# RMS-norm feature sums moved from TensorE accumulation to running VectorE adds, across the prologue, mixer and dense stages

A Trainium2 kernel in raw Bass, reviewed for correctness before it was run.

## The reference

~~~python
import math
import jax, jax.numpy as jnp
from jax import lax
import numpy as np
D_MODEL = 1024
BATCH = 1
SEQ = 256
DEPTH = 2
DEC_BATCH = 8
DEC_SEQ = 4
PAST_LEN = 1024
PAGE_SIZE = 128
HG_HEADS = 4
HG_DIM = 128
HG_WIDTH = HG_HEADS * HG_DIM
SSM_HEADS = 8
SSM_HEAD_DIM = 64
SSM_WIDTH = SSM_HEADS * SSM_HEAD_DIM
SSM_GROUPS = 2
SSM_STATE = 128
SSM_CONV = 4
SSM_CONV_DIM = SSM_WIDTH + 2 * SSM_GROUPS * SSM_STATE
ATT_WINDOWS = (128, 512, 2048)
ATT_DILATIONS = (1, 4, 16)
ATT_N_GROUPS = 3
ATT_HEADS = 4
ATT_HEAD_DIM = 64
ATT_WIDTH = ATT_HEADS * ATT_HEAD_DIM
ATT_KEYS = 128
ATT_BLOCK = 128
ATT_SCALE = ATT_HEAD_DIM ** -0.5
SCAN_CHUNK = 64
OFF_HG = 0
OFF_SSM = OFF_HG + 4 * HG_WIDTH
OFF_ATT = OFF_SSM + SSM_WIDTH + SSM_CONV_DIM + SSM_HEADS
OFF_GATE = OFF_ATT + ATT_N_GROUPS * 3 * ATT_WIDTH
N_IN = OFF_GATE + 3 * D_MODEL
D_FF = 11 * D_MODEL // 4
N_EXPERTS = 8
TOP_K = 2
D_FF_EXPERT = 7 * D_MODEL // 2
N_DENSE = (DEPTH + 1) // 2
N_MOE = DEPTH // 2
EPS = 1e-6
kernel_name = 'hybrid_hgrn2_ssd_dilated_decoder_step'
def rms_norm(x, gain):
    xf = x.astype(jnp.float32)
    y = xf * lax.rsqrt(jnp.mean(xf * xf, axis=-1, keepdims=True) + EPS)
    return (y * gain.astype(jnp.float32)).astype(x.dtype)
def _pad_time(a, pad):
    return jnp.pad(a, [(0, 0), (0, pad)] + [(0, 0)] * (a.ndim - 2))
def _to_chunks(a, c):
    b, l = a.shape[:2]
    return jnp.moveaxis(a.reshape((b, l // c, c) + a.shape[2:]), 1, 0)
def _from_chunks(a):
    n, b, c = a.shape[:3]
    return jnp.moveaxis(a, 0, 1).reshape((b, n * c) + a.shape[3:])
def hgrn2_recurrence(q, k, logf, v, s0):
    L = q.shape[1]
    c = min(SCAN_CHUNK, L)
    pad = (-L) % c
    qs, ks, fs, vs = [_to_chunks(_pad_time(a.astype(jnp.float32), pad), c) for a in (q, k, logf, v)]
    causal = jnp.tril(jnp.ones((c, c), dtype=bool))
    def step(S, inp):
        qc, kc, fc, vc = inp
        G = jnp.cumsum(fc, axis=1)
        rel = jnp.where(causal[None, :, :, None, None], G[:, :, None] - G[:, None, :], -jnp.inf)
        attn = jnp.einsum('bthd,bshd,btshd->bhts', qc, kc, jnp.exp(rel))
        o = (jnp.einsum('bhts,bshv->bthv', attn, vc)
             + jnp.einsum('bthd,bhdv->bthv', qc * jnp.exp(G), S))
        g_last = G[:, -1]
        k_dec = kc * jnp.exp(g_last[:, None] - G)
        S = jnp.exp(g_last)[..., None] * S + jnp.einsum('bshd,bshv->bhdv', k_dec, vc)
        return S, o
    S, o = lax.scan(step, s0.astype(jnp.float32), (qs, ks, fs, vs))
    return _from_chunks(o)[:, :L], S
def ssd_recurrence(x, dt, a, bm, cm, h0):
    b, L, H, P = x.shape
    G, N = bm.shape[2], bm.shape[3]
    R = H // G
    c = min(SCAN_CHUNK, L)
    pad = (-L) % c
    x = x.reshape(b, L, G, R, P)
    dt = dt.reshape(b, L, G, R)
    xs, dts, bs, cs = [_to_chunks(_pad_time(t.astype(jnp.float32), pad), c) for t in (x, dt, bm, cm)]
    la = a.astype(jnp.float32).reshape(G, R)
    causal = jnp.tril(jnp.ones((c, c), dtype=bool))
    def step(h, inp):
        xc, dtc, bc, cc = inp
        cum = jnp.cumsum(dtc * la, axis=1)
        rel = jnp.where(causal[None, :, :, None, None], cum[:, :, None] - cum[:, None, :], -jnp.inf)
        cb = jnp.einsum('btgn,bsgn->btsg', cc, bc)
        w = cb[..., None] * jnp.exp(rel) * dtc[:, None]
        y = jnp.einsum('btsgr,bsgrp->btgrp', w, xc)
        y = y + jnp.einsum('btgn,bgrpn->btgrp', cc, h) * jnp.exp(cum)[..., None]
        c_last = cum[:, -1]
        w_in = jnp.exp(c_last[:, None] - cum) * dtc
        h = jnp.exp(c_last)[..., None, None] * h + jnp.einsum('bsgrp,bsgn,bsgr->bgrpn', xc, bc, w_in)
        return h, y
    h, y = lax.scan(step, h0.astype(jnp.float32).reshape(b, G, R, P, N), (xs, dts, bs, cs))
    y = _from_chunks(y)[:, :L].reshape(b, L, H, P)
    return y, h.reshape(b, H, P, N)
def causal_dwconv(prefix, u, w, bias):
    L = u.shape[1]
    full = jnp.concatenate([prefix.astype(u.dtype), u], axis=1)
    y = bias
    for j in range(SSM_CONV):
        y = y + full[:, j:j + L] * w[j]
    return y, full[:, -(SSM_CONV - 1):]
def dilated_attention_prompt(q, k, v, dil):
    b, L, H, D = q.shape
    M = L // dil
    P = min(ATT_BLOCK, M)
    Mp = -(-M // P) * P
    nb = Mp // P
    def classes(a):
        return jnp.pad(a.reshape(b, M, dil, H, D), ((0, 0), (0, Mp - M), (0, 0), (0, 0), (0, 0)))
    def band(a):
        ap = jnp.pad(a, ((0, 0), (P, 0), (0, 0), (0, 0), (0, 0)))
        prev = ap[:, :Mp].reshape(b, nb, P, dil, H, D)
        cur = ap[:, P:].reshape(b, nb, P, dil, H, D)
        return jnp.concatenate([prev, cur], axis=2)
    qb = classes(q).reshape(b, nb, P, dil, H, D)
    kb = band(classes(k))
    vb = band(classes(v)).astype(jnp.float32)
    s = jnp.einsum('bnqrhd,bnkrhd->bnrhqk', qb, kb, preferred_element_type=jnp.float32) * ATT_SCALE
    iq = jnp.arange(P)[:, None]
    ik = jnp.arange(2 * P)[None, :]
    dist = P + iq - ik
    blk = jnp.arange(nb)[:, None, None]
    valid = (dist >= 0) & (dist <= ATT_KEYS) & (blk * P - P + ik >= 0)
    s = jnp.where(valid[None, :, None, None], s, -jnp.inf)
    m = jnp.max(s, axis=-1, keepdims=True)
    p = jnp.exp(s - m)
    den = jnp.sum(p, axis=-1, keepdims=True)
    o = jnp.einsum('bnrhqk,bnkrhd->bnqrhd', p, vb) / jnp.transpose(den, (0, 1, 4, 2, 3, 5))
    lse = jnp.transpose((m + jnp.log(den))[..., 0], (0, 1, 4, 2, 3))
    o = o.reshape(b, Mp, dil, H, D)[:, :M].reshape(b, L, H, D)
    lse = lse.reshape(b, Mp, dil, H)[:, :M].reshape(b, L, H)
    return o, lse
def dilated_attention_sample(q, k, v, buf, dil):
    wb, S = buf.shape[1], q.shape[1]
    keys = jnp.concatenate([buf[:, :, 0].astype(k.dtype), k], axis=1)
    vals = jnp.concatenate([buf[:, :, 1].astype(v.dtype), v], axis=1)
    idx = wb + jnp.arange(S)[:, None] - dil * jnp.arange(ATT_KEYS + 1)[None, :]
    valid = idx >= 0
    idx = jnp.maximum(idx, 0)
    kg = keys[:, idx]
    vg = vals[:, idx].astype(jnp.float32)
    s = jnp.einsum('bshd,bsjhd->bshj', q, kg, preferred_element_type=jnp.float32) * ATT_SCALE
    s = jnp.where(valid[None, :, None, :], s, -jnp.inf)
    m = jnp.max(s, axis=-1, keepdims=True)
    p = jnp.exp(s - m)
    den = jnp.sum(p, axis=-1, keepdims=True)
    o = jnp.einsum('bshj,bsjhd->bshd', p, vg) / den
    return o, (m + jnp.log(den))[..., 0]
def token_mixers(h, lb, w_in, hg_norm, conv_w, conv_b, dt_bias, a_log, d_skip, ssm_norm,
                 q_norm, k_norm, w_out_hg, w_out_ssm, w_out_att, w_o,
                 hg_s0, ssm_h0, conv_prefix, kv_bufs):
    b, L, _ = h.shape
    proj = h @ w_in
    hq, hf, hi, hg = jnp.split(proj[..., OFF_HG:OFF_SSM], 4, axis=-1)
    heads = lambda t: t.reshape(b, L, HG_HEADS, HG_DIM)
    fgate = lb + (1.0 - lb) * jax.nn.sigmoid(hf.astype(jnp.float32))
    o_hg, s_hg = hgrn2_recurrence(heads(jax.nn.silu(hq)), heads(1.0 - fgate),
                                  heads(jnp.log(fgate)), heads(hi), hg_s0)
    y_hg = (rms_norm(o_hg, hg_norm) * jax.nn.silu(heads(hg).astype(jnp.float32)))
    y_hg = y_hg.reshape(b, L, HG_WIDTH).astype(h.dtype)
    ssm = proj[..., OFF_SSM:OFF_ATT]
    z = ssm[..., :SSM_WIDTH]
    xbc = ssm[..., SSM_WIDTH:SSM_WIDTH + SSM_CONV_DIM]
    dt_raw = ssm[..., SSM_WIDTH + SSM_CONV_DIM:]
    xbc_c, conv_state = causal_dwconv(conv_prefix, xbc, conv_w, conv_b)
    xbc_c = jax.nn.silu(xbc_c)
    gn = SSM_GROUPS * SSM_STATE
    xs = xbc_c[..., :SSM_WIDTH].reshape(b, L, SSM_HEADS, SSM_HEAD_DIM)
    bm = xbc_c[..., SSM_WIDTH:SSM_WIDTH + gn].reshape(b, L, SSM_GROUPS, SSM_STATE)
    cm = xbc_c[..., SSM_WIDTH + gn:].reshape(b, L, SSM_GROUPS, SSM_STATE)
    dt = jax.nn.softplus(dt_raw.astype(jnp.float32) + dt_bias.astype(jnp.float32))
    a = -jnp.exp(a_log.astype(jnp.float32))
    y, s_ssm = ssd_recurrence(xs, dt, a, bm, cm, ssm_h0)
    y = y + d_skip.astype(jnp.float32)[:, None] * xs.astype(jnp.float32)
    y_ssm = rms_norm(y.reshape(b, L, SSM_WIDTH) * jax.nn.silu(z.astype(jnp.float32)), ssm_norm)
    y_ssm = y_ssm.astype(h.dtype)
    att = proj[..., OFF_ATT:OFF_GATE].reshape(b, L, ATT_N_GROUPS, 3, ATT_HEADS, ATT_HEAD_DIM)
    outs, lses, new_kv = [], [], []
    for g in range(ATT_N_GROUPS):
        qg = rms_norm(att[:, :, g, 0], q_norm[g])
        kg = rms_norm(att[:, :, g, 1], k_norm[g])
        vg = att[:, :, g, 2]
        if kv_bufs is None:
            o, lse = dilated_attention_prompt(qg, kg, vg, ATT_DILATIONS[g])
            keep = min(ATT_WINDOWS[g], L)
            new_kv.append(jnp.stack([kg, vg], axis=2)[:, L - keep:])
        else:
            o, lse = dilated_attention_sample(qg, kg, vg, kv_bufs[g], ATT_DILATIONS[g])
            new_kv.append(jnp.stack([kg, vg], axis=2))
        outs.append(o)
        lses.append(lse)
    wts = jax.nn.softmax(jnp.stack(lses), axis=0)
    y_att = jnp.sum(wts[..., None] * jnp.stack(outs), axis=0)
    y_att = y_att.reshape(b, L, ATT_WIDTH).astype(h.dtype)
    gates = jax.nn.sigmoid(proj[..., OFF_GATE:].astype(jnp.float32)).reshape(b, L, 3, D_MODEL)
    mixed = (gates[:, :, 0] * (y_hg @ w_out_hg)
             + gates[:, :, 1] * (y_ssm @ w_out_ssm)
             + gates[:, :, 2] * (y_att @ w_out_att))
    out = mixed.astype(h.dtype) @ w_o
    return out, (s_hg, s_ssm, conv_state, new_kv[0], new_kv[1], new_kv[2])
def swiglu(h, w_up, w_down):
    g, u = jnp.split(h @ w_up, 2, axis=-1)
    return (jax.nn.silu(g) * u) @ w_down
def moe_swiglu(h, w_router, w_up, w_down):
    logits = jnp.einsum('bld,de->ble', h, w_router, preferred_element_type=jnp.float32)
    top_v, top_i = lax.top_k(logits, TOP_K)
    top_w = jax.nn.softmax(top_v, axis=-1)
    combine = jnp.sum(top_w[..., None] * jax.nn.one_hot(top_i, N_EXPERTS, dtype=jnp.float32), axis=-2)
    out = jnp.zeros(h.shape, jnp.float32)
    for e in range(N_EXPERTS):
        out = out + combine[..., e:e + 1] * swiglu(h, w_up[e], w_down[e])
    return out.astype(h.dtype)
def setup_inputs(seed: int = 0) -> dict:
    key = jax.random.key(seed)
    ks = iter(jax.random.split(key, 40))
    f32 = jnp.float32
    nrm = lambda shape, scale: scale * jax.random.normal(next(ks), shape, f32)
    gain = lambda shape: 1.0 + 0.02 * jax.random.normal(next(ks), shape, f32)
    kv_shape = lambda w: (DEPTH, DEC_BATCH, min(w, PAST_LEN), 2, ATT_HEADS, ATT_HEAD_DIM)
    dt0 = jnp.exp(jax.random.uniform(next(ks), (DEPTH, SSM_HEADS), f32, math.log(1e-3), math.log(0.1)))
    dt_bias = dt0 + jnp.log(-jnp.expm1(-dt0))
    a_log = jnp.log(jax.random.uniform(next(ks), (DEPTH, SSM_HEADS), f32, 1.0, 16.0))
    return {
        'x_prompt': nrm((BATCH, SEQ, D_MODEL), 1.0),
        'x_sample': nrm((DEC_BATCH, DEC_SEQ, D_MODEL), 1.0),
        'state_hgrn': nrm((DEPTH, DEC_BATCH, HG_HEADS, HG_DIM, HG_DIM), 0.5),
        'state_ssm': nrm((DEPTH, DEC_BATCH, SSM_HEADS, SSM_HEAD_DIM, SSM_STATE), 0.3),
        'state_conv': nrm((DEPTH, DEC_BATCH, SSM_CONV - 1, SSM_CONV_DIM), 1.0),
        'cache_kv_w128': nrm(kv_shape(ATT_WINDOWS[0]), 1.0),
        'cache_kv_w512': nrm(kv_shape(ATT_WINDOWS[1]), 1.0),
        'cache_kv_w2048': nrm(kv_shape(ATT_WINDOWS[2]), 1.0),
        'w_in': nrm((DEPTH, D_MODEL, N_IN), D_MODEL ** -0.5),
        'mix_norm': gain((DEPTH, D_MODEL)),
        'hgrn_lb_logits': nrm((DEPTH, HG_WIDTH), 1.0),
        'hgrn_norm': gain((DEPTH, HG_DIM)),
        'ssm_conv_w': nrm((DEPTH, SSM_CONV, SSM_CONV_DIM), SSM_CONV ** -0.5),
        'ssm_conv_b': nrm((DEPTH, SSM_CONV_DIM), 0.02),
        'ssm_dt_bias': dt_bias,
        'ssm_a_log': a_log,
        'ssm_d': gain((DEPTH, SSM_HEADS)),
        'ssm_norm': gain((DEPTH, SSM_WIDTH)),
        'att_q_norm': gain((DEPTH, ATT_N_GROUPS, ATT_HEAD_DIM)),
        'att_k_norm': gain((DEPTH, ATT_N_GROUPS, ATT_HEAD_DIM)),
        'w_out_hgrn': nrm((DEPTH, HG_WIDTH, D_MODEL), HG_WIDTH ** -0.5),
        'w_out_ssm': nrm((DEPTH, SSM_WIDTH, D_MODEL), SSM_WIDTH ** -0.5),
        'w_out_att': nrm((DEPTH, ATT_WIDTH, D_MODEL), ATT_WIDTH ** -0.5),
        'w_o': nrm((DEPTH, D_MODEL, D_MODEL), D_MODEL ** -0.5),
        'ffn_norm': gain((DEPTH, D_MODEL)),
        'w_ffn_up': nrm((N_DENSE, D_MODEL, 2 * D_FF), D_MODEL ** -0.5),
        'w_ffn_down': nrm((N_DENSE, D_FF, D_MODEL), D_FF ** -0.5),
        'w_router': nrm((N_MOE, D_MODEL, N_EXPERTS), D_MODEL ** -0.5),
        'w_moe_up': nrm((N_MOE, N_EXPERTS, D_MODEL, 2 * D_FF_EXPERT), D_MODEL ** -0.5),
        'w_moe_down': nrm((N_MOE, N_EXPERTS, D_FF_EXPERT, D_MODEL), D_FF_EXPERT ** -0.5),
    }
def reference(x_prompt, x_sample, state_hgrn, state_ssm, state_conv, cache_kv_w128, cache_kv_w512,
              cache_kv_w2048, w_in, mix_norm, hgrn_lb_logits, hgrn_norm, ssm_conv_w, ssm_conv_b,
              ssm_dt_bias, ssm_a_log, ssm_d, ssm_norm, att_q_norm, att_k_norm, w_out_hgrn, w_out_ssm,
              w_out_att, w_o, ffn_norm, w_ffn_up, w_ffn_down, w_router, w_moe_up, w_moe_down):
    lb_soft = jax.nn.softmax(hgrn_lb_logits.astype(jnp.float32), axis=0)
    lb_table = jnp.cumsum(lb_soft, axis=0) - lb_soft[0]
    def run(x, layer_state):
        new_states = []
        for l in range(DEPTH):
            hg_s0, ssm_h0, conv_prefix, kv_bufs = layer_state(l, x.shape[0], x.dtype)
            h = rms_norm(x, mix_norm[l])
            mix_out, st = token_mixers(h, lb_table[l], w_in[l], hgrn_norm[l], ssm_conv_w[l], ssm_conv_b[l],
                                       ssm_dt_bias[l], ssm_a_log[l], ssm_d[l], ssm_norm[l],
                                       att_q_norm[l], att_k_norm[l], w_out_hgrn[l], w_out_ssm[l],
                                       w_out_att[l], w_o[l], hg_s0, ssm_h0, conv_prefix, kv_bufs)
            x = x + mix_out
            h = rms_norm(x, ffn_norm[l])
            if l % 2 == 0:
                x = x + swiglu(h, w_ffn_up[l // 2], w_ffn_down[l // 2])
            else:
                x = x + moe_swiglu(h, w_router[l // 2], w_moe_up[l // 2], w_moe_down[l // 2])
            new_states.append(st)
        return x, [jnp.stack(f) for f in zip(*new_states)]
    def fresh_state(l, b, dtype):
        return (jnp.zeros((b, HG_HEADS, HG_DIM, HG_DIM), jnp.float32),
                jnp.zeros((b, SSM_HEADS, SSM_HEAD_DIM, SSM_STATE), jnp.float32),
                jnp.zeros((b, SSM_CONV - 1, SSM_CONV_DIM), dtype),
                None)
    def cached_state(l, b, dtype):
        return (state_hgrn[l], state_ssm[l], state_conv[l],
                (cache_kv_w128[l], cache_kv_w512[l], cache_kv_w2048[l]))
    y_prompt, (p_hgrn, p_ssm, p_conv, p_kv128, p_kv512, p_kv2048) = run(x_prompt, fresh_state)
    y_sample, (s_hgrn, s_ssm, s_conv, s_kv128, s_kv512, s_kv2048) = run(x_sample, cached_state)
    return (y_prompt, y_sample, p_hgrn, p_ssm, p_conv, p_kv128, p_kv512, p_kv2048,
            s_hgrn, s_ssm, s_conv, s_kv128, s_kv512, s_kv2048)
_drawn_inputs = setup_inputs
def setup_inputs(seed=0):
    import zlib
    import numpy as np
    out = dict(_drawn_inputs(seed))
    spreads = {}
    factors = {'hgrn_norm': 2.814, 'ssm_d': 2.881, 'att_q_norm': 7.192, 'att_k_norm': 3.927}
    for name, (base, spread) in spreads.items():
        noise = np.random.default_rng([zlib.crc32(name.encode()), seed]).standard_normal(out[name].shape)
        drawn = base * np.exp(spread * noise) if base else spread * noise
        out[name] = __import__('jax').numpy.asarray(drawn.astype(out[name].dtype))
    for name, factor in factors.items():
        out[name] = (out[name] * factor).astype(out[name].dtype)
    return out
~~~

## The kernel before

This version passed the check below.

Parts that the change does not touch are left out, as marked.

~~~python
from contextlib import ExitStack
import concourse.bass as bass
from concourse import mybir
F32 = mybir.dt.float32
I32 = mybir.dt.int32
U32 = mybir.dt.uint32
ALU = mybir.AluOpType
ACT = mybir.ActivationFunctionType
AX = mybir.AxisListType
P = 128
D = 1024
KT = D // P
TP, DB, DS = 256, 8, 4
TS = DB * DS
T = TP + TS
DEPTH = 2
HH, SH, AH = 4, 8, 4
AG = 3
CONV = 4
TAIL = CONV - 1
NEXP = 8
FF = 11 * D // 4
FE = 7 * D // 2
NDT = FF // P
EPS = 1e-6
NEG = -1e30
LN_MIN = 1e-19
SCALE = 64 ** -0.5
OFF_SSM = 4 * HH * P
OFF_DT = OFF_SSM + 512 + 1024
OFF_ATT = OFF_DT + SH
N_IN = OFF_ATT + AG * 3 * 256 + 3 * D
BLK = [(0, 128), (128, 128), (256, 32)]
LEVELS = [1, 2, 4, 8, 16, 32, 64, 128]
PADW = TAIL + TP
PADT = PADW + DB * (TAIL + DS)
CW = PADT - TAIL
SLAB = 2048
RING = 4
ESLAB = 4608
MRING = 7
CAP = 96
TT = CAP // 32
FA, FB = 512, 384
V_MIX, V_FFN, V_CW, V_CB, V_SN, V_HN, V_LB, V_QN, V_KN, V_N = 0, 8, 16, 48, 56, 60, 61, 65, 68, 71
NS_HG, NS_SSM, NS_AG, NS_OUT, NS_WO = 8, 6, 21, 5, 4
N_PROJ = 2 * (NS_HG + NS_SSM + NS_AG)
AT_VTOK, AT_LEVEL, AT_SAME, AT_DT, AT_KD, AT_CTAIL, AT_HG_ST, AT_TOKC = 14, 19, 20, 27, 35, 36, 37, 39
AT_HEAD, AT_QK, AT_HG_MEAN = (38, 40, 43, 45), (42, 49, 62), 47
AT_XTOK, AT_BTOK, AT_EVENT, AT_SSM_ST, AT_STATE, AT_SSM_MEAN, AT_KV = 50, 51, 52, 54, (55, 58, 61, 64), 67, 69
QK_BANKS = ((4, 0, 2, 1), (0, 1, 2, 4), (0, 1, 2, 3))
GATE0 = 46
NKEY = 128 + 4 * 128 + 4 * 64 + AG * TS
NS_MIX = NS_HG + NS_SSM + NS_AG + NS_OUT + NS_WO
NS_DUP, NS_DDN = NDT, 2 * KT
NS_DENSE = NS_DUP + NS_DDN
SIG_MAX = 2.0 ** 62
PER = dict(
    x_gained=8, x_squared=8, rstd_ready=1, h_ready=8,
    hg_exp=3, hg_plus=1, hg_sig=1, hg_clamped=1, hg_log=1, hg_gated=1, hg_zeroed=1,
    lvl_dist=8, lvl_decay=8, lvl_q=8, lvl_k=8,
    kd_dist=1, kd_decay=1, kd_ready=1, hg_tail=1, qe_ready=1,
    vexp_ready=4, s0_scaled=4, hg_osq=1, hg_rstd=1, hg_done=1,
    conv_done=1, conv_exp=1, xs_ready=1, conv_tail=1, z_exp=1, z_gated=1,
    dt_neg=1, dt_log=1, dt_cum=1, dt_exp=1, dt_ready=1,
    w_exp=8, w_ready=8, bexp_ready=2, h0_scaled=4, ep_ready=4,
    ssm_y=1, ssm_ysq=1, ssm_rstd=1, ssm_done=1,
    qk_sq=3, qk_rstd=3, qk_ready=3, sc_neg=8, sc_exp=8, sc_ready=8,
    qx_ready=1, ss_neg=1, ss_exp=1, ss_ready=1, two_summed=8, mixed_ready=8,
)
FFN_PER = dict(f_gained=8, f_squared=8, f_rstd=1, f_ready=8)
def hybrid_decoder(nc, x_prompt, x_sample, state_hgrn, state_ssm, state_conv, cache_kv_w128, cache_kv_w512,
                   cache_kv_w2048, w_in, mix_norm, hgrn_lb_logits, hgrn_norm, ssm_conv_w, ssm_conv_b,
                   ssm_dt_bias, ssm_a_log, ssm_d, ssm_norm, att_q_norm, att_k_norm, w_out_hgrn, w_out_ssm,
                   w_out_att, w_o, ffn_norm, w_ffn_up, w_ffn_down, w_router, w_moe_up, w_moe_down,
                   y_prompt, y_sample, p_hgrn, p_ssm, p_conv, p_kv128, p_kv512, p_kv2048,
                   s_hgrn, s_ssm, s_conv, s_kv128, s_kv512, s_kv2048):
    ctx = ExitStack()
    with ctx:
        def sb(name, shape, dt=F32):
            return ctx.enter_context(nc.sbuf_tensor(name, shape, dt))
        def sem(name):
            return ctx.enter_context(nc.semaphore(name))
        mem = sb("mem", [P, 18816 + 16384 + RING * SLAB])
        arena = mem[:, 0:18816]
        over = mem[:, 18816:18816 + 16384]
        ring = mem[:, 18816 + 16384:18816 + 16384 + RING * SLAB]
        slot = [ring[:, i * SLAB:(i + 1) * SLAB] for i in range(RING)]
        xT = sb("xT", [P, KT, T])
        hflat = sb("hflat", [P, KT * T])
        hT = hflat[:, :].rearrange("p (k t) -> p k t", k=KT)
        MOE0 = 11136
        eslot = [mem[:, MOE0 + i * ESLAB:MOE0 + (i + 1) * ESLAB] for i in range(MRING)]
        def view(base, at, *shape):
            n = 1
            for s in shape:
                n *= s
            v = base[:, at:at + n]
            if len(shape) == 2:
# ... lines 100 to 112 left out
        G = view(arena, A0, 4, T)
# ... lines 114 to 174 left out
        PM_GAP = 10280 - 3456
# ... lines 176 to 200 left out
        PT = [view(arena, 17280, 1, 384), view(arena, 17664, 2, 384)]
        ident = sb("ident", [P, P])
        ones = sb("ones", [P, P])
        pairs = sb("pairs", [P, P])
        lmask = sb("lmask", [P, 7, P])
# ... lines 206 to 215 left out
        hmask = sb("hmask", [P, 2 * AH])
        tmask = sb("tmask", [P, 2 * DS])
        reset = sb("reset", [P, T])
        iota = sb("iota", [P, P])
        steps = sb("steps", [P, 5 * T])
        dts = steps[0:SH, :].rearrange("p (i t) -> p i t", i=5)
        hg = [view(arena, 2688, KT, CAP), view(steps, 0, KT, CAP)]
        kb_half = [v[0:64, 5:9, :] for v in whole] + [view(steps[0:64, :], 0, 4, 256), view(over[0:64, :], 1280, 4, 256)]
        vecs = sb("vecs", [P, DEPTH, V_N])
        lb = sb("lb", [P, DEPTH, 2, 4])
        hv = sb("hv", [SH, DEPTH, 3])
        wdt = sb("wdt", [P, KT, SH])
        dskip = sb("dskip", [P, DEPTH, 4])
        ep = sb("ep", [P, 4, TS])
        col = sb("col", [P, 40])
        eps = sb("eps", [P, 1])
        lbe = sb("lbe", [P, DEPTH, 4])
        bank = [ctx.enter_context(nc.psum_tensor(f"bank{i}", [P, 512], F32)) for i in range(8)]
        signals = {name: sem(name) for name in PER | FFN_PER}
        raised = dict.fromkeys(PER | FFN_PER, 0)
        def at(name, L, k=1):
            return signals[name], L * PER[name] + k
        def at_norm(name, L, which, k=1):
            if which == 0:
                return at(name, L, k)
            return signals[FFN_NAME[name]], k
        def norm_signal(name, which):
            return FFN_NAME[name] if which else name
        FFN_NAME = dict(x_gained="f_gained", x_squared="f_squared", rstd_ready="f_rstd", h_ready="f_ready")
        def up(name):
            raised[name] += 1
            return signals[name], 1
        bank_filled = [sem(f"bank_filled{i}") for i in range(8)]
        bank_drained = [sem(f"bank_drained{i}") for i in range(8)]
        slab_in = [sem(f"slab_in{i}") for i in range(RING)]
        st_out = sem("st_out")
        ident_ready, consts_ready, vecs_in, x_in = map(sem, ("ident_ready", "consts_ready", "vecs_in", "x_in"))
        lb_ready, wdt_in, cstate_in, stored = map(sem, ("lb_ready", "wdt_in", "cstate_in", "stored"))
        s0_in = [sem(f"s0_in{i}") for i in range(2)]
        h0_in = [sem(f"h0_in{i}") for i in range(2)]
        conv_out, kv_out = [0] * DEPTH, [0] * DEPTH
        up_exp, a_ready, lb_exp = map(
            sem, ("up_exp", "a_ready", "lb_exp"))
        stores = [0]
        k_in = [sem(f"k_in{i}") for i in range(8)]
        k_used, om_used = sem("k_used"), sem("om_used")
        act_order, dve_order, pool_order = sem("act_order"), sem("dve_order"), sem("pool_order")
        jobs, fills = {}, [0] * 8
        def job(key, b):
            assert key not in jobs, key
            jobs[key] = (b, fills[b])
            fills[b] += 1
        acc_n = [0]
        def acc_job(key):
            job(key, 5 + acc_n[0] % 3)
            acc_n[0] += 1
        def level_banks(i):
# ... lines 273 to 277 left out
        def plan_mixer(L):
            job(("norm", L, 0), 0)
            for t in range(N_PROJ):
                acc_job(("proj", L, t))
# ... lines 282 to 390 left out
        def plan_dense(L):
            job(("norm", L, 1), 0)
            for s in range(NS_DUP):
                for t in range(2):
                    acc_job(("up", L, s, t))
            for m in range(KT):
                acc_job(("down", L, m))
# ... lines 398 to 420 left out
        KEY_BUFFER = [0, 1, 2, 0, 1, 2, 0, 1]
        VALUE_BUFFER = [6, 2, 0, 1, 3, 4, 7, 5]
# ... lines 423 to 444 left out
        def plan_slabs(L):
# ... lines 446 to 455 left out
            if L == 0:
                for s in range(NS_DUP):
                    add_slab(("up", L, s, 1), (0, rows_of(w_ffn_up[L], 0, KT, P * s, P)),
                             (KT * P, rows_of(w_ffn_up[L], 0, KT, FF + P * s, P)))
                for s in range(NS_DDN):
# ... lines 461 to 473 left out
        LOOP = dict(m_pick=1, m_sel=1, m_gathered=2, m_hg=4, m_turned=1, m_weights=TT, m_scattered=8, m_added=8,
                    m_slab=21, m_exp=2 * TT, m_gated=2 * TT, m_hid=2 * TT, m_hidden=7, m_hidT=7, m_y=2)
        loop_signals = {name: sem(name) for name in LOOP}
        loop_raised = dict.fromkeys(LOOP, 0)
        (htok_zeroed, w_router_in, rounds_ready, rank_moved, dve_loop, top_apart, top_exp, chosen_ready, router_x,
         router_sq, token_rstd) = map(
            sem, ("htok_zeroed", "w_router_in", "rounds_ready", "rank_moved", "dve_loop", "top_apart", "top_exp",
                  "chosen_ready", "router_x", "router_sq", "token_rstd"))
        NDVE = 4 * NEXP + 7
# ... lines 483 to 499 left out
        PERSLOT = len(eslabs) // MRING
# ... lines 501 to 663 left out
        def _(pool):
# ... lines 665 to 669 left out
            def say(ins, name, L, k=1):
                ins.then_inc(*up(name))
                pool.wait_ge(*at(name, L, k))
            gp = nc.gpsimd
# ... lines 674 to 676 left out
            pool.wait_ge(ident_ready, 1)
            step(gp.memset(ones[:, :], 1.0))
            step(gp.memset(eps[:, :], EPS))
            step(gp.memset(pairs[:, :], 0.0))
# ... lines 681 to 683 left out
            for i, h in enumerate(LEVELS[:7]):
# ... lines 685 to 688 left out
                step(gp.affine_select(out=v, in_=v, compare_op=ALU.is_ge, fill=0.0, base=h - 1,
                                      pattern=[[2 * h, P // (2 * h)], [0, h]], channel_multiplier=-1))
            step(gp.affine_select(out=causal[:, :], in_=ones[:, :], compare_op=ALU.is_ge, fill=0.0, base=0,
                                  pattern=[[1, P]], channel_multiplier=-1))
            step(gp.memset(seqm[:, :], 1.0))
# ... lines 694 to 785 left out
        def _(pe):
# ... lines 787 to 814 left out
            def run(products):
                for _ in products:
                    pass
            def proj_tile(L, t):
                if t % 2 == 0:
                    take_slab(KT, 2 * P)
                w = slab(n_slab[0], KT, 2 * P)
                key = ("proj", L, t)
                acc = open_bank(key)
                src = xg if t < 2 else hT
                for k in range(KT):
                    if t == 0:
                        pe.wait_ge(*at("x_gained", L, k + 1))
                    if t == 2:
                        pe.wait_ge(*at("h_ready", L, k + 1))
                    c0 = P * (t % 2)
                    ins = put(acc[:, 0:T], w[:, k, c0:c0 + P], src[:, k, :], k == 0, k == KT - 1)
                    if k == KT - 1:
                        close_bank(ins, key)
                        n_slab[0] += t % 2
                    yield
            def proj_slab(L, keys, nk, src):
                w = take_slab(nk, P * len(keys))
                for i, key in enumerate(keys):
                    close_bank(contract(key, w, P * i, nk, src), key)
                n_slab[0] += 1
            def mean_over_features(L, which):
                acc = open_bank(("norm", L, which))
                for k in range(KT):
                    pe.wait_ge(*at_norm("x_squared", L, which, k + 1))
                    ins = put(acc[:, 0:T], ones[:, :], hT[:, k, :], k == 0, k == KT - 1)
                close_bank(ins, ("norm", L, which))
            def token_rows(key, src, blk, tiles, fourfold=True):
                t0, n = BLK[blk]
                acc = open_bank(key)
                for i, m in enumerate(tiles):
                    if blk == 2 and fourfold:
                        for r in range(0, P, TS):
                            ins = put(acc[r:r + TS, P * i:P * i + P], src[:, m, TP:T], ident[:, :])
                    else:
                        ins = turn(acc[0:n, P * i:P * i + P], src[:, m, t0:t0 + n])
                    if i == len(tiles) - 1:
                        close_bank(ins, key)
                    yield
            def value_rows(L):
                for t in range(8, 12):
                    pe.wait_ge(*drained(("proj", L, t)))
                for b in range(3):
                    yield from token_rows(("vtok", L, b), hgp, b, range(8, 12))
            def conv_state(L):
                acc = open_bank(("cstate", L))
                pe.wait_ge(cstate_in, 16 * (L + 1))
                for m in range(KT):
                    ins = turn(acc[:, 24 * m:24 * m + 24], crows[0:24, P * m:P * m + P])
                    if m == KT - 1:
                        close_bank(ins, ("cstate", L))
                    yield
            def level(L, i):
                if i == "same":
                    kk, qq = hgp[:, 4:8], hgp[:, 0:4]
# ... lines 875 to 961 left out
            def hgrn_means(L):
                pe.wait_ge(*at("hg_osq", L))
                for h in range(HH):
                    acc = open_bank(("hg_m", L, h))
                    close_bank(put(acc[:, 0:T], ones[:, :], osq[:, h, :]), ("hg_m", L, h))
                    yield
            def conv_tails(L):
# ... lines 969 to 996 left out
            def ssd_b_rows(L):
                for b in range(2):
                    yield from token_rows(("btok", L, b), xs, b, (4, 5))
                for g in range(2):
                    acc = open_bank(("cb", L, g))
                    B, C = xs[:, 4 + g, :], xs[:, 6 + g, :]
# ... lines 1003 to 1075 left out
            def ssd_mean(L):
                acc = open_bank(("ssm_m", L))
                pe.wait_ge(*at("ssm_ysq", L))
                for j in range(4):
                    ins = put(acc[:, 0:T], ones[:, :], cve4[:, j, :], j == 0, j == 3)
                    if j == 3:
                        close_bank(ins, ("ssm_m", L))
# ... lines 1083 to 1276 left out
            def step_widths(L):
                acc = open_bank(("dt", L))
                for k in range(KT):
                    r = 32 * (k % 4)
                    ins = put(acc[r:r + SH, 0:T], wdt[:, k, :], hT[:, k, :], k < 4, k >= 4)
                close_bank(ins, ("dt", L))
            def skip_columns():
# ... lines 1284 to 1365 left out
            def router_tile(m):
# ... lines 1367 to 1372 left out
                for b, (t0, n) in enumerate(BLK):
                    ins = put(acc[0:n, 8 * b:8 * b + 8], hT[:, m, t0:t0 + n], wr[:, m, :], m == 0 and b == 0,
                              m == KT - 1 and b == 2)
                if m == KT - 1:
                    close_bank(ins, ("logits", 0))
                pe.wait_ge(router_sq, m + 1)
                for b, (t0, n) in enumerate(BLK):
                    ins = put(sums[0:n, b:b + 1], xsq[:, m, t0:t0 + n], ones[:, 0:1], m == 0 and b == 0,
                              m == KT - 1 and b == 2)
                if m == KT - 1:
                    close_bank(ins, ("sums", 0))
                for b, (t0, n) in enumerate(BLK):
                    key = ("htok", b, m // 4)
                    rows = open_bank(key) if m % 4 == 0 else psum(key)
                    ins = turn(rows[0:n, P * (m % 4):P * (m % 4) + P], hT[:, m, t0:t0 + n])
                    if m % 4 == 3:
                        close_bank(ins, key)
            def dense(L):
                for s in range(NS_DUP):
                    w = take_slab(2 * KT, P)
                    for t in range(2):
                        key = ("up", L, s, t)
                        acc = open_bank(key)
                        src = xg if s == 0 else hT
                        for k in range(KT):
                            if s == 0 and t == 0:
                                pe.wait_ge(*at_norm("x_gained", L, 1, k + 1))
                            if s == 1 and t == 0:
                                pe.wait_ge(*at_norm("h_ready", L, 1, k + 1))
                            ins = put(acc[:, 0:T], w[:, KT * t + k, :], src[:, k, :], k == 0, k == KT - 1)
                        close_bank(ins, key)
# ... lines 1404 to 1407 left out
                for m in range(KT):
                    acc = open_bank(("down", L, m))
                    for half in range(2):
                        w = take_slab(h, P)
                        for k in range(h):
                            if m == 0:
                                pe.wait_ge(*drained(("up", L, half * h + k, 1)))
                            ins = put(acc[:, 0:T], w[:, k, :], ff[:, half * h + k, :],
                                      half == 0 and k == 0, half == 1 and k == h - 1)
# ... lines 1417 to 1440 left out
            for b, (t0, n) in enumerate(BLK):
                for c in range(b + 1):
                    rows = P if c < b else n
                    to = ones[0:P, 0:n] if c < b else causal[0:n, 0:n]
                    put(acc[0:n, 8 * b:8 * b + 8], to, chosen[0:rows, c, :], b == 0, False)
            for b, (t0, n) in enumerate(BLK):
                ins = put(acc[0:1, 32:32 + NEXP], ones[0:n, 0:1], chosen[0:n, b, :], False, b == 2)
            close_bank(ins, ("rank", 0))
            for k in range(6):
# ... lines 1450 to 1571 left out
        def _(act):
# ... lines 1573 to 1577 left out
            def say(ins, name, L, k=1):
                ins.then_inc(*up(name))
                act.wait_ge(*at(name, L, k))
            def say_norm(ins, name, L, which, k=1):
                ins.then_inc(*up(norm_signal(name, which)))
                act.wait_ge(*at_norm(name, L, which, k))
            def empty(ins, key):
                ins.then_inc(bank_drained[jobs[key][0]], 1)
# ... lines 1586 to 1594 left out
            def features_mean(L, which):
                for m in range(KT):
                    if L > 0 and which == 0:
                        act.wait_ge(*drained(("down", L - 1, m)))
                    if which == 1:
                        act.wait_ge(*drained(("wo", L, m)))
                    say_norm(fn(hT[:, m, :], xT[:, m, :], ACT.Square), "x_squared", L, which, m + 1)
                act.wait_ge(consts_ready, 1)
                step(fn(rstd[:, 0:1], eps[:, :], ACT.Ln))
                key = ("norm", L, which)
                act.wait_ge(*filled(key))
                empty(fn(rstd, psum(key)[:, 0:T], ACT.Ln, scale=1.0 / D, bias=eps[:, :]), key)
                say_norm(fn(rstd, rstd, ACT.Exp, scale=-0.5), "rstd_ready", L, which)
            def level_decay(L, i):
                act.wait_ge(*at("lvl_dist", L, i + 1))
# ... lines 1610 to 1647 left out
            def dt_log(L):
                act.wait_ge(*at("dt_neg", L))
                step(fn(dts[0:SH, 1, :], dts[0:SH, 1, :], ACT.Exp))
                say(fn(dts[0:SH, 1, :], dts[0:SH, 1, :], ACT.Ln, bias=ones[0:SH, 0:1]), "dt_log", L)
            def dt_exp(L):
                act.wait_ge(*at("dt_cum", L))
# ... lines 1654 to 1841 left out
            def dense(L):
                features_mean(L, 1)
                for s in range(NS_DUP):
                    key = ("up", L, s, 0)
                    e = ffe[s % 4]
                    if s >= 3:
                        act.wait_ge(*drained(("up", L, max(s - 4, 0), 1)))
                    if s == 0:
                        act.wait_ge(*drained(("up", L, 0, 0)))
                        fn(ffe[3], e, ACT.Tanh, scale=0.5).then_inc(up_exp, 1)
                        continue
# ... lines 1853 to 1952 left out
                    copy_out(yrows[0:n, b, 512 * k:512 * k + 512], key, psum(key)[0:n, :])
        @block.vector
        def _(dve):
            count = [0]
            ve = nc.vector
            def step(ins):
                count[0] += 1
                ins.then_inc(dve_order, 1)
                dve.wait_ge(dve_order, count[0])
            def say(ins, name, L, k=1):
                ins.then_inc(*up(name))
                dve.wait_ge(*at(name, L, k))
            def empty(ins, key):
                ins.then_inc(bank_drained[jobs[key][0]], 1)
                dve.wait_ge(*drained(key))
            def tt(out, a, b, op):
                return ve.tensor_tensor(out, a, b, op)
            def sigmoid_times(out, tanh, b):
                return ve.scalar_tensor_tensor(out, tanh, 1.0, b, ALU.add, ALU.mult)
            def halved(out, a, b, op):
                return ve.scalar_tensor_tensor(out, a, 0.5, b, ALU.mult, op)
            def plus(v, name, L, k=1):
                say(ve.tensor_scalar(v, v, 1.0, SIG_MAX, ALU.add, ALU.min), name, L, k)
            def gain(L, which, m):
                v = (V_FFN if which else V_MIX) + m
                ins = ve.tensor_scalar(xg[:, m, :], xT[:, m, :], vecs[:, L, v:v + 1], None, ALU.mult)
                ins.then_inc(*up(norm_signal("x_gained", which)))
                dve.wait_ge(*at_norm("x_gained", L, which, m + 1))
            def normalise(L, which):
                dve.wait_ge(*at_norm("rstd_ready", L, which))
                v = V_MIX if which == 0 else V_FFN
                for m in range(KT):
                    ins = ve.scalar_tensor_tensor(hT[:, m, :], xT[:, m, :], vecs[:, L, v + m:v + m + 1], rstd,
                                                  ALU.mult, ALU.mult)
                    ins.then_inc(*up(norm_signal("h_ready", which)))
                    dve.wait_ge(*at_norm("h_ready", L, which, m + 1))
            def hgrn_inputs(L):
                dve.wait_ge(*at("hg_exp", L, 1))
                step(sigmoid_times(hgp[:, 0:4, :], qt, hgp[:, 0:4, :]))
                dve.wait_ge(*at("hg_exp", L, 2))
                plus(dist, "hg_plus", L, 1)
                dve.wait_ge(*at("hg_sig", L, 1))
                for h in range(HH):
                    step(ve.tensor_scalar(dist[:, h, :], dist[:, h, :], lb[:, L, 1, h:h + 1], lb[:, L, 0, h:h + 1],
                                          ALU.mult, ALU.add))
                say(ve.tensor_scalar(G, dist, LN_MIN, None, ALU.max), "hg_clamped", L)
                step(ve.tensor_scalar(hgp[:, 4:8, :], dist, -1.0, 1.0, ALU.mult, ALU.add))
                dve.wait_ge(*at("hg_log", L))
                for h in range(HH):
                    step(ve.tensor_tensor_scan(G[:, h, :], reset[:, :], G[:, h, :], 0.0, ALU.mult, ALU.add))
                level_dist(L, 0)
                dve.wait_ge(*at("hg_exp", L, 3))
                say(sigmoid_times(hgp[:, 12:16, :], kt, hgp[:, 12:16, :]), "hg_gated", L)
                step(ve.memset(xpad[:, :, 0:TAIL], 0.0))
                key = ("cstate", L)
                dve.wait_ge(*filled(key))
                dst = xpad[:, :, PADW:PADT].rearrange("p m (b c) -> p m b c", b=DB)[:, :, :, 0:TAIL]
# ... lines 2010 to 2288 left out
            def mixer(L):
# ... lines 2290 to 2340 left out
                    key = ("out", L, br, m)
                    g = gates[:, 8 * br + m, :]
                    dve.wait_ge(*filled(key))
                    empty(sigmoid_times(g, g, psum(key)[:, 0:T]), key)
                for n in range(8):
                    prompt_scores(L, n)
                    for br, m in out_beside_scores(n):
                        gated(br, m)
                sample_rows(L)
                for m in range(4, KT):
                    gated(1, m)
                for pair in range(4):
                    sample_heads(L, pair)
                sample_output(L)
                if L == DEPTH - 1:
                    step(ve.memset(route, 0.0))
                    ve.memset(htok[:, 2, :], 0.0).then_inc(htok_zeroed, 1)
                    dve.wait_ge(htok_zeroed, 1)
                for m in range(KT):
                    gated(2, m)
                    dve.wait_ge(*at("two_summed", L, m + 1))
                    say(tt(gates[:, m, :], gates[:, m, :], gates[:, 16 + m, :], ALU.add), "mixed_ready", L, m + 1)
                for m in range(KT):
                    key = ("wo", L, m)
                    dve.wait_ge(*filled(key))
                    empty(halved(xT[:, m, :], psum(key)[:, 0:T], xT[:, m, :], ALU.add), key)
                    if L == 0:
                        gain(L, 1, m)
                    if L == DEPTH - 1:
                        g = V_FFN + m
                        ins = ve.tensor_scalar(hT[:, m, :], xT[:, m, :], vecs[:, L, g:g + 1], None, ALU.mult)
                        ins.then_inc(router_x, 1)
                        dve.wait_ge(router_x, m + 1)
            def dense(L):
                normalise(L, 1)
                dve.wait_ge(stored, 16 * kv_out[L])
                for s in range(NS_DUP):
                    e = ffe[s % 4]
                    if s == 0:
                        key = ("up", L, 0, 0)
                        dve.wait_ge(*filled(key))
                        empty(tt(e, psum(key)[:, 0:T], rstd, ALU.mult), key)
                        key = ("up", L, 0, 1)
                        dve.wait_ge(*filled(key))
                        step(halved(ff[:, 0, :], psum(key)[:, 0:T], rstd, ALU.mult))
                        dve.wait_ge(up_exp, 1)
                        step(sigmoid_times(e, ffe[3], e))
                        empty(tt(ff[:, 0, :], ff[:, 0, :], e, ALU.mult), key)
                        continue
                    dve.wait_ge(up_exp, s + 1)
                    key = ("up", L, s, 0)
                    empty(sigmoid_times(e, e, psum(key)[:, 0:T]), key)
                    key = ("up", L, s, 1)
                    dve.wait_ge(*filled(key))
                    empty(halved(ff[:, s, :], e, psum(key)[:, 0:T], ALU.mult), key)
                for m in range(KT):
                    key = ("down", L, m)
                    dve.wait_ge(*filled(key))
                    empty(tt(xT[:, m, :], xT[:, m, :], psum(key)[:, 0:T], ALU.add), key)
                    gain(L + 1, 0, m)
            def lower_bounds():
                dve.wait_ge(lb_exp, 1)
                step(tt(s4, lbe[:, 0, :], lbe[:, 1, :], ALU.add))
                step(ve.reciprocal(s4, s4))
                for L in range(DEPTH):
                    step(tt(lbe[:, L, :], lbe[:, L, :], s4, ALU.mult))
                step(tt(s4, lbe[:, 0, :], lbe[:, 1, :], ALU.add))
                step(tt(lb[:, 0, 0, :], lbe[:, 0, :], lbe[:, 0, :], ALU.subtract))
                step(tt(lb[:, 1, 0, :], s4, lbe[:, 0, :], ALU.subtract))
                step(ve.tensor_scalar(lb[:, :, 1, :], lb[:, :, 0, :], -1.0, 1.0, ALU.mult, ALU.add))
            def attention_masks():
                dve.wait_ge(consts_ready, 1)
                dI = yall[:, 0:2, 0:P].bitcast(I32)
                tI = yall[:, 4:6, 0:P].bitcast(I32)
                tF = yall[:, 6:8, 0:P]
                nearF = yall[:, 2, 4:4 + P]
                for g, dil in enumerate((1, 4, 16)):
                    out = amask[:, :, P * g:P * g + P]
                    step(ve.tensor_scalar(tI, dI, dil - 1, None, ALU.bitwise_and))
                    step(ve.tensor_copy(tF, tI))
                    step(ve.tensor_scalar(tF, tF, 0.0, None, ALU.is_equal))
                    step(ve.tensor_copy(out, dI))
                    if g == 0:
                        step(ve.tensor_scalar(nearF, out[:, 1, :], 128.0, None, ALU.is_le))
                    step(ve.tensor_scalar(out, out, 0.0, None, ALU.is_ge))
                    step(tt(out, out, tF, ALU.mult))
                    if g == 0:
                        step(tt(out[:, 1, :], out[:, 1, :], nearF, ALU.mult))
                    step(ve.tensor_scalar(out, out, 1.0, -NEG, ALU.subtract, ALU.mult))
# ... lines 2430 to 2435 left out
                step(ve.tensor_scalar(rI[:, 0:1], pI[:, 0:1], 3, None, ALU.bitwise_and))
                step(ve.tensor_scalar(rI[:, 1:2], pI[:, 0:1], 6, None, ALU.logical_shift_right))
                for i, shift, low in ((2, 3, 3), (3, 2, 7), (4, 4, 1)):
                    step(ve.tensor_scalar(rI[:, i:i + 1], pI[:, 0:1], shift, None, ALU.logical_shift_right))
                    step(ve.tensor_scalar(rI[:, i:i + 1], rI[:, i:i + 1], low, None, ALU.bitwise_and))
                step(ve.tensor_copy(rF[:, 0:5], rI[:, 0:5]))
                step(ve.scalar_tensor_tensor(seq_p, pair_p, 2.0, seq_p, ALU.mult, ALU.add))
                step(ve.tensor_scalar(qI, cI, 3, None, ALU.bitwise_and))
                step(ve.tensor_copy(tok_c, qI))
                step(ve.tensor_scalar(cI, cI, 2, None, ALU.logical_shift_right))
                step(ve.tensor_copy(seq_c, cI))
                step(ve.tensor_scalar(smask[:, :], iota[:, :], tok_p, None, ALU.is_ge))
                step(ve.tensor_scalar(rmask[:, :], iota[:, 0:DS], tok_p, None, ALU.is_equal))
                step(ve.tensor_scalar(hmask[:, :], iota[:, 0:2 * AH], head_p, None, ALU.is_equal))
                step(ve.scalar_tensor_tensor(half_p, half_p, float(DS), tok_p, ALU.mult, ALU.add))
                step(ve.tensor_scalar(tmask[:, :], iota[:, 0:2 * DS], half_p, None, ALU.is_equal))
                step(ve.tensor_scalar(seq_c, seq_c, seq_p, None, ALU.is_equal))
                for g in range(AG):
                    o = nmask[:, TS * g:TS * g + TS]
                    step(ve.tensor_scalar(o, tok_c, tok_p, None, ALU.is_le if g == 0 else ALU.is_equal))
                    step(tt(o, o, seq_c, ALU.mult))
                for v in (smask, rmask, nmask):
                    step(ve.tensor_scalar(v[:, :], v[:, :], 1.0, -NEG, ALU.subtract, ALU.mult))
            dve.wait_ge(*drained(("vecs", 0)))
            for b in range(3):
                dve.wait_ge(*drained(("xin", b, 1)))
            for m in range(KT):
                gain(0, 0, m)
            dve.wait_ge(*drained(("vecs", 1)))
            l0, l1 = (vecs[:, L, V_LB:V_LB + 4] for L in range(DEPTH))
            m4, s4 = col[:, 0:4], col[:, 4:8]
            step(tt(m4, l0, l1, ALU.max))
            step(tt(lbe[:, 0, :], l0, m4, ALU.subtract))
            ins = tt(lbe[:, 1, :], l1, m4, ALU.subtract)
            ins.then_inc(lb_ready, 1)
            dve.wait_ge(lb_ready, 1)
            for L in range(DEPTH):
                mixer(L)
                if L == 0:
                    dense(L)
            dve.wait_ge(stored, 16 * kv_out[1])
            key = ("logits", 0)
            dve.wait_ge(*filled(key))
            step(ve.tensor_copy(lg[:, 0:2, :].rearrange("p b e -> p (b e)"), psum(key)[:, 0:16]))
            empty(ve.tensor_copy(lg[0:TS, 2, :], psum(key)[0:TS, 16:24]), key)
            for b, (t0, n) in enumerate(BLK):
                step(ve.max(top[0:n, b, :], lg[0:n, b, :]))
                step(ve.max_index(topi[0:n, b, :], top[0:n, b, :], lg[0:n, b, :]))
            step(ve.tensor_copy(topf.rearrange("p b e -> p (b e)"), topi.rearrange("p b e -> p (b e)")))
            step(tt(pick, iota[:, 0:NEXP].unsqueeze(1).unsqueeze(1).to_broadcast([P, 3, 2, NEXP]),
                    topf[:, :, 0:2].unsqueeze(3).to_broadcast([P, 3, 2, NEXP]), ALU.is_equal))
            ins = tt(chosen, pick[:, :, 0, :], pick[:, :, 1, :], ALU.add)
            ins.then_inc(chosen_ready, 1)
            dve.wait_ge(chosen_ready, 1)
            e1, den, p1, p2 = (rw[:, i, :] for i in range(4))
            step(tt(e1, top[:, :, 1], top[:, :, 0], ALU.subtract))
            dve.wait_ge(token_rstd, 1)
# ... lines 2493 to 2515 left out
            with dve.Fori(0, nr) as r:
# ... lines 2517 to 2584 left out
                dve.wait_ge(rank_moved, r * 3 + 3)
        assert raised == {k: DEPTH * v for k, v in PER.items()} | FFN_PER, raised
        assert loop_raised == {k: NEXP * v for k, v in LOOP.items()}, loop_raised
_INS = ['x_prompt', 'x_sample', 'state_hgrn', 'state_ssm', 'state_conv', 'cache_kv_w128', 'cache_kv_w512',
# ... lines 2589 to 2591 left out
_OUTS = [(1, 256, 1024), (8, 4, 1024), (2, 1, 4, 128, 128), (2, 1, 8, 64, 128), (2, 1, 3, 1024),
# ... lines 2593 to 2595 left out
def kernel(**inputs):
# ... lines 2597 to 2602 left out
    for name in _INS:
        a = _np.ascontiguousarray(inputs[name])
        arrays[f"in_{name}_dram"] = a
        args.append(nc.dram_tensor(f"in_{name}_dram", a.shape, _mybir.dt.from_np(a.dtype), kind="ExternalInput").ap())
    for i, shape in enumerate(_OUTS):
        args.append(nc.dram_tensor(f"out_{i}_dram", shape, _mybir.dt.float32, kind="ExternalOutput").ap())
# ... lines 2609 to 2612 left out
~~~

## The change

The norm's mean over features used eight accumulating ones-matmuls, one per 128-feature tile of squares. The change has VectorE fold the squares into `hT[:, 0, :]` as ScalarE produces them, using a new helper `add_square`, so that TensorE issues a single ones-matmul per norm. A new signal, `x_summed` (`f_summed` for the FFN norm), tells TensorE that the sum is complete. The adds are placed one tile behind the residual updates in the `wo` and `down` loops so that VectorE seldom waits for ScalarE.

~~~diff
--- before.py
+++ after.py
@@ -55,9 +55,9 @@
 NS_DUP, NS_DDN = NDT, 2 * KT
 NS_DENSE = NS_DUP + NS_DDN
 SIG_MAX = 2.0 ** 62
 PER = dict(
-    x_gained=8, x_squared=8, rstd_ready=1, h_ready=8,
+    x_gained=8, x_squared=8, x_summed=1, rstd_ready=1, h_ready=8,
     hg_exp=3, hg_plus=1, hg_sig=1, hg_clamped=1, hg_log=1, hg_gated=1, hg_zeroed=1,
     lvl_dist=8, lvl_decay=8, lvl_q=8, lvl_k=8,
     kd_dist=1, kd_decay=1, kd_ready=1, hg_tail=1, qe_ready=1,
     vexp_ready=4, s0_scaled=4, hg_osq=1, hg_rstd=1, hg_done=1,
@@ -67,9 +67,9 @@
     ssm_y=1, ssm_ysq=1, ssm_rstd=1, ssm_done=1,
     qk_sq=3, qk_rstd=3, qk_ready=3, sc_neg=8, sc_exp=8, sc_ready=8,
     qx_ready=1, ss_neg=1, ss_exp=1, ss_ready=1, two_summed=8, mixed_ready=8,
 )
-FFN_PER = dict(f_gained=8, f_squared=8, f_rstd=1, f_ready=8)
+FFN_PER = dict(f_gained=8, f_squared=8, f_summed=1, f_rstd=1, f_ready=8)
 def hybrid_decoder(nc, x_prompt, x_sample, state_hgrn, state_ssm, state_conv, cache_kv_w128, cache_kv_w512,
                    cache_kv_w2048, w_in, mix_norm, hgrn_lb_logits, hgrn_norm, ssm_conv_w, ssm_conv_b,
                    ssm_dt_bias, ssm_a_log, ssm_d, ssm_norm, att_q_norm, att_k_norm, w_out_hgrn, w_out_ssm,
                    w_out_att, w_o, ffn_norm, w_ffn_up, w_ffn_down, w_router, w_moe_up, w_moe_down,
@@ -240,9 +240,9 @@
                 return at(name, L, k)
             return signals[FFN_NAME[name]], k
         def norm_signal(name, which):
             return FFN_NAME[name] if which else name
-        FFN_NAME = dict(x_gained="f_gained", x_squared="f_squared", rstd_ready="f_rstd", h_ready="f_ready")
+        FFN_NAME = dict(x_gained="f_gained", x_squared="f_squared", x_summed="f_summed", rstd_ready="f_rstd", h_ready="f_ready")
         def up(name):
             raised[name] += 1
             return signals[name], 1
         bank_filled = [sem(f"bank_filled{i}") for i in range(8)]
@@ -839,12 +839,10 @@
                     close_bank(contract(key, w, P * i, nk, src), key)
                 n_slab[0] += 1
             def mean_over_features(L, which):
                 acc = open_bank(("norm", L, which))
-                for k in range(KT):
-                    pe.wait_ge(*at_norm("x_squared", L, which, k + 1))
-                    ins = put(acc[:, 0:T], ones[:, :], hT[:, k, :], k == 0, k == KT - 1)
-                close_bank(ins, ("norm", L, which))
+                pe.wait_ge(*at_norm("x_summed", L, which))
+                close_bank(put(acc[:, 0:T], ones[:, :], hT[:, 0, :]), ("norm", L, which))
             def token_rows(key, src, blk, tiles, fourfold=True):
                 t0, n = BLK[blk]
                 acc = open_bank(key)
                 for i, m in enumerate(tiles):
@@ -1977,8 +1975,16 @@
                 v = (V_FFN if which else V_MIX) + m
                 ins = ve.tensor_scalar(xg[:, m, :], xT[:, m, :], vecs[:, L, v:v + 1], None, ALU.mult)
                 ins.then_inc(*up(norm_signal("x_gained", which)))
                 dve.wait_ge(*at_norm("x_gained", L, which, m + 1))
+            def add_square(L, which, m):
+                dve.wait_ge(*at_norm("x_squared", L, which, m + 1))
+                ins = tt(hT[:, 0, :], hT[:, 0, :], hT[:, m, :], ALU.add)
+                if m < KT - 1:
+                    step(ins)
+                else:
+                    ins.then_inc(*up(norm_signal("x_summed", which)))
+                    dve.wait_ge(*at_norm("x_summed", L, which))
             def normalise(L, which):
                 dve.wait_ge(*at_norm("rstd_ready", L, which))
                 v = V_MIX if which == 0 else V_FFN
                 for m in range(KT):
@@ -2365,8 +2371,12 @@
                     dve.wait_ge(*filled(key))
                     empty(halved(xT[:, m, :], psum(key)[:, 0:T], xT[:, m, :], ALU.add), key)
                     if L == 0:
                         gain(L, 1, m)
+                        if m > 1:
+                            add_square(L, 1, m - 1)
+                if L == 0:
+                    add_square(L, 1, KT - 1)
                     if L == DEPTH - 1:
                         g = V_FFN + m
                         ins = ve.tensor_scalar(hT[:, m, :], xT[:, m, :], vecs[:, L, g:g + 1], None, ALU.mult)
                         ins.then_inc(router_x, 1)
@@ -2397,8 +2407,11 @@
                     key = ("down", L, m)
                     dve.wait_ge(*filled(key))
                     empty(tt(xT[:, m, :], xT[:, m, :], psum(key)[:, 0:T], ALU.add), key)
                     gain(L + 1, 0, m)
+                    if m > 1:
+                        add_square(L + 1, 0, m - 1)
+                add_square(L + 1, 0, KT - 1)
             def lower_bounds():
                 dve.wait_ge(lb_exp, 1)
                 step(tt(s4, lbe[:, 0, :], lbe[:, 1, :], ALU.add))
                 step(ve.reciprocal(s4, s4))
@@ -2460,8 +2473,10 @@
             for b in range(3):
                 dve.wait_ge(*drained(("xin", b, 1)))
             for m in range(KT):
                 gain(0, 0, m)
+            for m in range(1, KT):
+                add_square(0, 0, m)
             dve.wait_ge(*drained(("vecs", 1)))
             l0, l1 = (vecs[:, L, V_LB:V_LB + 4] for L in range(DEPTH))
             m4, s4 = col[:, 0:4], col[:, 4:8]
             step(tt(m4, l0, l1, ALU.max))
~~~

## The check

The check is the build for the chip, then a run in the instruction-level simulator with its race detector on. The run must end, and the outputs must be finite and agree with the reference within bounds. The ways it can end:

A. it passes
B. a data race: two accesses to the same memory (SBUF, PSUM or DRAM) that nothing orders, a PSUM bank conflict among them
C. a semaphore race: a wait that different increments can meet, or an increment or clear that is not ordered with a wait and can change what the wait sees
D. deadlock or hang: instructions wait on each other for ever, whether the build finds the cycle, the simulator stops, or the run times out
E. NaN or inf turns up in an output or on the way
F. wrong values: finite, but they differ from the reference by more than the check allows
G. a read of memory that was never written or still holds another tile's data, or an access out of bounds
H. the build refuses the kernel: no space, an operand or instruction that the hardware rules do not allow, or a check of the builder such as low-precision accumulation
I. the chip stops the program with an error

## The review, before the run

**Counts of the new signal.** `x_summed=1` in `PER` requires 2 raises over the kernel. One comes from `add_square(0, 0, 7)` in the prologue and one from `add_square(L + 1, 0, KT - 1)` in `dense(0)`. `f_summed` requires 1, raised by `add_square(L, 1, KT - 1)` in `mixer(0)`. The closing assertion on `raised` holds. TensorE waits for `L*1+1` (or 1 for the FFN norm), which matches.

**Trips of `add_square`.** In the `wo` and `down` loops, `if m > 1` gives tiles 1 to 6 and the trailing call gives tile 7. The prologue covers 1 to 7. Tile 0 is the accumulator, so all eight tiles are counted once.

**Squares, ScalarE to VectorE.** `add_square` waits for `x_squared` at `m + 1`. The first call waits for 2, so tiles 0 and 1 are both written. For the adds in the `wo` and `down` loops, ScalarE's square of tile m needs `drained(("wo", L, m))` or `drained(("down", L - 1, m))`, which VectorE raised before the matching add. No cycle is visible there.

**`hT[:, 0, :]`, VectorE to TensorE and back.** Partial adds go through `step`, which waits for each. The last add raises the summed signal, and the matmul reads after it. `normalise` overwrites `hT` only after `rstd_ready`, which follows the filled norm bank. Later squares follow drains that VectorE raises after its adds.

**Bank 0.** There is one fill per norm job, with one `close_bank`. `hgrn_means` already uses the same single-shot `put` form. Summing in fp32 before the matmul changes only rounding.

**Prologue.** VectorE now needs ScalarE's layer-0 squares before it reaches `lb_ready`. If ScalarE waited for `lb_ready` ahead of `features_mean(0, 0)`, this would lock. The omitted lines hide that order, but it is not the main worry.

**Least trusted place: the tail of the `wo` loop in `mixer`.** The new lines are inserted between two `if` blocks that both belonged to the `for m` body:

- `if L == 0:` with `add_square(L, 1, KT - 1)` stands at the indentation of `for m`, so it ends the loop.
- The old `if L == DEPTH - 1:` follows, still indented one level deeper. Python therefore takes it as part of the new `if L == 0:` body.

With `DEPTH = 2`, that block needs L = 0 and L = 1 together. It is dead code. The eight `tensor_scalar` writes of the gained `xT` into `hT`, and the eight `ins.then_inc(router_x, 1)`, are never emitted. The block does not even run once after the loop.

`router_x` stays at 0 instead of reaching 8. It exists to hand those `hT` tiles to TensorE, and `router_tile(m)` reads `hT[:, m, t0:t0 + n]` for the logits and the token rows. Its opening lines are omitted, but they must hold the wait on `router_x` at `m + 1`, beside the visible `pe.wait_ge(router_sq, m + 1)`. The engines meet only through semaphores, as the Trainium skill's page "Trainium Architecture — The Big Picture" says, so nothing else can release TensorE.

TensorE stops at the first router tile and never closes `("logits", 0)`. VectorE has skipped its own `router_x` waits, runs on to `dve.wait_ge(*filled(key))` for the logits, and stops too. The rest of the MoE layer depends on that router result.

The builder's assertions do not notice: `router_x` is in neither `raised` nor `loop_raised`.

**Alternatives.** Had TensorE no wait on `router_x`, it would use stale `hT`, giving wrong values or a race. The semaphore's sole visible purpose makes that unlikely. Everything before the router looks ordered, so no earlier failure is expected.

A 1%, B 2%, C 1%, D 92%, E 0.5%, F 2%, G 0.5%, H 0.5%, I 0.5%.

Forecast: D

## The result

The version deadlocked.

~~~text
DeadlockException: Deadlock detected!
simulate(): machine quiescent with 39 timeline(s) still parked — deadlock:
  core 0 I-15864: parked on SemWait { wait: SyncWait { sync_type: semaphore, id: 176, ant_name: Some("bank_drained5"), wait_mode: sem_ge_imm, wait_value: Some(111), wait_reg: None }, receive_overhead_ns: 8 }
  core 0 I-15866: parked on DeviceAcquire { device: Engine { engine: Activation, component: WAIT_STAGE }, role: OTHER, parts: DeviceParts { mask: 65535, mode: 0 } }
  core 0 I-18900: parked on SemWait { wait: SyncWait { sync_type: semaphore, id: 168, ant_name: Some("bank_filled5"), wait_mode: sem_ge_imm, wait_value: Some(111), wait_reg: None }, receive_overhead_ns: 7 }
  core 0 I-18902: parked on DeviceAcquire { device: Engine { engine: DVE, component: WAIT_STAGE }, role: OTHER, parts: DeviceParts { mask: 65535, mode: 0 } }
  core 0 I-19848: parked on SemWait { wait: SyncWait { sync_type: semaphore, id: 96, ant_name: Some("barrier_Pool_Activation_PE_DVE_SP_gather"), wait_mode: sem_ge_imm, wait_value: Some(4), wait_reg: None }, receive_overhead_ns: 8 }
  core 0 I-559: parked on SemWait { wait: SyncWait { sync_type: semaphore, id: 229, ant_name: Some("rounds_ready"), wait_mode: sem_ge_imm, wait_value: Some(1), wait_reg: None }, receive_overhead_ns: 0 }
  core 0 I-6987: parked on DeviceAcquire { device: Engine { engine: PE, component: WAIT_STAGE }, role: OTHER, parts: DeviceParts { mask: 65535, mode: 0 } }
  core 0 I-6987: parked on SemWait { wait: SyncWait { sync_type: semaphore, id: 235, ant_name: Some("router_x"), wait_mode: sem_ge_imm, wait_value: Some(1), wait_reg: None }, receive_overhead_ns: 29 }
  core 0 I-6988: parked on DeviceAcquire { device: Engine { engine: PE, component: WAIT_STAGE }, role: OTHER, parts: DeviceParts { mask: 65535, mode: 0 } }
  core 0 I-6989: parked on DeviceAcquire { device: Engine { engine: PE, component: WAIT_STAGE }, role: OTHER, parts: DeviceParts { mask: 65535, mode: 0 } }
  core 0 I-6991: parked on DeviceAcquire { device: Engine { engine: PE, component: WAIT_STAGE }, role: OTHER, parts: DeviceParts { mask: 65535, mode: 0 } }
  core 0 I-6992: parked on DeviceAcquire { device: Engine { engine: PE, component: WAIT_STAGE }, role: OTHER, parts: DeviceParts { mask: 65535, mode: 0 } }
  core 0 I-6993: parked on DeviceAcquire { device: Engine { engine: PE, component: WAIT_STAGE }, role: OTHER, parts: DeviceParts { mask: 65535, mode: 0 } }
  core 0 I-6995: parked on DeviceAcquire { device: Engine { engine: PE, component: WAIT_STAGE }, role: OTHER, parts: DeviceParts { mask: 65535, mode: 0 } }
[cut]
~~~

## The repair

A later version passed the same check. Against the failing version:

~~~diff
--- before.py
+++ after.py
@@ -2368,20 +2368,20 @@
                     say(tt(gates[:, m, :], gates[:, m, :], gates[:, 16 + m, :], ALU.add), "mixed_ready", L, m + 1)
                 for m in range(KT):
                     key = ("wo", L, m)
                     dve.wait_ge(*filled(key))
                     empty(halved(xT[:, m, :], psum(key)[:, 0:T], xT[:, m, :], ALU.add), key)
                     if L == 0:
                         gain(L, 1, m)
                         if m > 1:
                             add_square(L, 1, m - 1)
-                if L == 0:
-                    add_square(L, 1, KT - 1)
+                        if m == KT - 1:
+                            add_square(L, 1, m)
                     if L == DEPTH - 1:
                         g = V_FFN + m
                         ins = ve.tensor_scalar(hT[:, m, :], xT[:, m, :], vecs[:, L, g:g + 1], None, ALU.mult)
                         ins.then_inc(router_x, 1)
                         dve.wait_ge(router_x, m + 1)
             def dense(L):
                 normalise(L, 1)
                 dve.wait_ge(stored, 16 * kv_out[L])
                 for s in range(NS_DUP):
~~~

## Why

**The fault.** It is a block that changed owner. Before the change, `if L == DEPTH - 1:` stood in the body of `for m in range(KT):` in `mixer`. The change put two lines directly above it:

`if L == 0:`
`add_square(L, 1, KT - 1)`

The first stands at the indentation of `for m`, so it ends the loop. The old `if L == DEPTH - 1:` kept its deeper indentation and became part of the new `if L == 0:` body. `DEPTH` is 2, so the block now needs L to be 0 and 1 together and is never entered.

**What is lost.** The eight instructions `ve.tensor_scalar(hT[:, m, :], xT[:, m, :], ...)` and their eight `ins.then_inc(router_x, 1)` are never emitted. VectorE's own `dve.wait_ge(router_x, m + 1)` goes with them, so VectorE does not stop there. The closing assertions do not see it, since `router_x` is in neither `PER`, `FFN_PER` nor `LOOP`.

**How the message comes about.** I-6987 is parked on `router_x` with `wait_value: Some(1)`, and the same number also appears against the PE wait stage. The value 1 is what `m + 1` gives for the first tile. This is no cycle between two waits: the waiter on TensorE has no matching increment in the printed program, as the only one shown was in the dead block.

The rest follows from TensorE's stop. I-18900 waits for `bank_filled5` to reach 111, and I-18902 beside it holds back at DVE's wait stage. I-15864 waits for `bank_drained5` to reach 111, and I-15866 beside it is at Activation's. The equal counts on one bank point to one job: TensorE should fill it, VectorE would then drain it, and ScalarE waits for that drain. In TensorE's program the missing fill must come after the `router_x` wait. The wait on `rounds_ready` at 1 belongs to the MoE stage, which was not reached.

**What the repair does.** It removes the two dedented lines and puts the last add inside the loop:

`if m == KT - 1:`
`add_square(L, 1, m)`

Both lie under the `if L == 0:` that was already in the loop body. The loop no longer ends early, and the unchanged `if L == DEPTH - 1:` belongs to it again. In layer 1 each trip emits the write of `hT` and the increment, so `router_x` climbs to 8. For layer 0 the adds keep their order: trip 7 adds tile 6, then tile 7. `f_summed` is still raised once.

This is a cure and not a silencing: the data that the router reads is written again, along with the signal for it. Every line of the repair serves this. The similar trailing `add_square(L + 1, 0, KT - 1)` in `dense` is not touched and does no harm, as no other statement follows that loop in its function. The later version passed with it and with the adds in the prologue.

**Not settled.** The lines that assign banks to the `wo` and `logits` jobs, and the order in which TensorE interleaves router tiles with `wo` products, are left out. So it is open whether job 111 of bank 5 is a `wo` tile or the logits. The cause is the same in either case.

## On a chip

It would hang on a chip too (not run): the increments are missing from the program itself, so TensorE would wait on `router_x` until the execution timeout. This rests on the code and on the Trainium skill's page "Debugging Trainium Hangs", which names unsatisfiable semaphore waits as a cause of kernel hangs.

## The review in hindsight

The forecast and the cause were right. The deciding step was to read the inserted lines by indentation: "Python therefore takes it as part of the new `if L == 0:` body." With `DEPTH = 2` that gave dead code, and from it eight missing increments of `router_x`. The tool names that semaphore at value 1, on TensorE, as predicted.

One step went further than its evidence. The review says that VectorE "runs on to `dve.wait_ge(*filled(key))` for the logits, and stops too". That supposes TensorE issues every `wo` product of layer 1 ahead of its first router tile. The printed lines do not show that order. VectorE may equally have stopped at a `wo` tile, and the report of `bank_filled5` at 111 does not say which. The forecast did not depend on it.

The prologue concern, left open as a possible lock on `lb_ready`, did not come about: the run reached the router wait of the last layer.

## What to carry to other kernels

When lines are inserted in front of an existing block in Python kernel code, check which loop or `if` owns the block afterwards, in the whole function and not only in the added lines. A dedented statement can end a loop and capture what follows it. For each semaphore increment in the neighbourhood, count again how often it is emitted. Count assertions guard only the signals entered in their tables, and a hand-made semaphore such as `router_x` can drop to zero increments without the build objecting.
